# A change to a kernel

A Trainium2 kernel in raw Bass. Each change is traced through the code before it is run; then its result is given, and at the end why.

## The inputs

From the reference program:

~~~python
D_MODEL = 1024
BATCH = 1
SEQ = 256
DEPTH = 2
GRID_W = 64
CTX_LEN = 256
N_MIXERS = 4
GROUP_W = D_MODEL // N_MIXERS
MIX_W = N_MIXERS * GROUP_W
HEAD_DIM = 64
N_FOURIER = GROUP_W // HEAD_DIM
N_DIFF = GROUP_W // HEAD_DIM
DIFF_QK = HEAD_DIM // 2
DIFF_V = HEAD_DIM
N_NA = GROUP_W // HEAD_DIM
NA_KH_MAX = 8
NA_KW = 16
N_GMLP = GROUP_W // HEAD_DIM
CHUNK = 128
D_FF = 2816
CONV_W = 3
ROPE_BASE = 10000.0
Q_BLOCK = 128
EPS = 1e-6
IN_W = GROUP_W + 3 * GROUP_W + 3 * GROUP_W + 2 * GROUP_W
N_MIXERS_2 = 3
D_FF_2 = 4 * D_MODEL
NORM_EPS = 1e-6
DN_K_HEADS = 8
DN_V_HEADS = 16
DN_HEAD_K = 128
DN_HEAD_V = 128
DN_GROUP = DN_V_HEADS // DN_K_HEADS
DN_K_DIM = DN_K_HEADS * DN_HEAD_K
DN_V_DIM = DN_V_HEADS * DN_HEAD_V
DN_QKV_DIM = 2 * DN_K_DIM + DN_V_DIM
DN_IN_DIM = DN_QKV_DIM + DN_V_DIM + 4 * DN_V_HEADS
SHORT_CONV = 5
DN_CHUNK = 64
GLA_HEADS = 4
GLA_K_DIM = D_MODEL // 2
GLA_V_DIM = D_MODEL
GLA_HEAD_K = GLA_K_DIM // GLA_HEADS
GLA_HEAD_V = GLA_V_DIM // GLA_HEADS
def setup_inputs(seed=0):
    out = dict(first_inputs(seed))
    for name, value in second_inputs(seed + 1).items():
        if name != "x":
            out[name + "_2"] = value
    return out
def setup_inputs(seed=0):
    import zlib
    import numpy as np
    out = dict(_drawn_inputs(seed))
    spreads = {}
    factors = {'g_mix': 8.0,
     'g_ffn': 5.98,
     'diff_qn': 8.0,
     'diff_kn': 8.0,
     'diff_subln': 38.549,
     'na_qn': 8.0,
     'na_kn': 8.0,
     'na_rpb': 64.0,
     'gmlp_norm': 8.0,
     'gmlp_b': 8.0,
     'ffn_conv_b': 6.5,
     'norm_mix_g_2': 6.658,
     'norm_ffn_g_2': 17.456,
     'dn_norm_g_2': 26.63,
     'gla_gate_b2_2': 6.503,
     'gla_norm_g_2': 48.032}
    for name, (base, spread) in spreads.items():
        noise = np.random.default_rng([zlib.crc32(name.encode()), seed]).standard_normal(out[name].shape)
        drawn = base * np.exp(spread * noise) if base else spread * noise
        out[name] = jnp.asarray(drawn.astype(out[name].dtype))
    for name, factor in factors.items():
        out[name] = (out[name] * factor).astype(out[name].dtype)
    return out
~~~

## The kernel

This version passes the check below. Parts that the changes do not touch are left out, as marked.

~~~python
import math
from contextlib import ExitStack
import numpy as np
import concourse.bass as bass
from concourse import mybir
F32 = mybir.dt.float32
ALU = mybir.AluOpType
ACT = mybir.ActivationFunctionType
AX = mybir.AxisListType
D = 1024
KT = D // 128
SEQ = 256
TOK = 2 * SEQ
DEPTH = 2
GRID_W = 64
EPS = 1e-6
RING = 4
CHUNK_COLS = 256
CHUNK = KT * CHUNK_COLS
D_FF = 2816
FT = D_FF // 128
PAIRS = FT // 2
D_FF2 = 4096
FT2 = D_FF2 // 128
# ... lines 25 to 32 left out
    at, out = 0, {}
# ... lines 34 to 45 left out
VEC = _offsets(VEC_SIZES)
C1_SIZES = [("blk32", 128), ("blk64", 128), ("rope", 128), ("cos", 256), ("sin", 256), ("dft_n", 1024),
            ("dft_c", 128), ("dft_s", 128), ("namask", 64)]
C1 = _offsets(C1_SIZES)
# ... lines 50 to 62 stand in the diff
    ctx = ExitStack()
    with ctx:
        def sb(name, cols):
            return ctx.enter_context(nc.sbuf_tensor(name, [128, cols], F32))
# ... lines 67 to 69 left out
        x_sb = sb("x_sb", KT * TOK)
        h_sb = sb("h_sb", KT * TOK)
        arena = sb("arena", 28672)
        vec = sb("vec", VEC["end"])
# ... lines 74 to 90 stand in the diff
        def v(name, n=1, at=0):
            return vec[:, VEC[name] + at:VEC[name] + at + n]
# ... lines 93 to 98 left out
        def spread(ap, n, axis):
            ap = ap.unsqueeze(axis)
            shape = list(ap.shape)
            shape[axis] = n
            return ap.to_broadcast(shape)
        P = area(0, 18 * 512, s=18)
# ... lines 105 to 116 left out
        act1 = area(0, FT * 512, k=FT)
        Z = area(FT * 512, 2048, q=4)
# ... lines 119 to 125 stand in the diff
                    scores_ready max_ready exp_done weights_ready wt_psum wt_ready o_ready o_copied
                    sub_sq sub_sum sub_rinv y_ready
                    z_init conv_done sig_tanh act_ready x_done""")
        slot_sem = [S[f"slot{i}"] for i in range(RING)]
        n_chunks = t["stream"].shape[0]
        at = {"chunk": 0, "result": 0}
        sched = {}
        def plan(name, chunks, results):
            sched[name] = (at["chunk"], at["result"])
            at["chunk"] += chunks
# ... lines 136 to 144 stand in the diff
        if BLOCKS == 2:
            plan_second(plan)
# ... lines 147 to 149 left out
        second = SecondBlock(B) if BLOCKS == 2 else None
# ... lines 151 to 203 stand in the diff
                    rho = 2 * c + half
                    if rho >= 4:
                        pe.wait_ge(S["bank_free"], r0 + rho - 3)
                    slot = (n0 + c) % RING
                    if c in TOKEN_MAJOR:
# ... lines 209 to 214 stand in the diff
                    else:
# ... lines 216 to 222 stand in the diff
                for g in range(groups):
                    arrived(pe, n)
                    for half in range(2):
                        rho = 2 * cp + half
                        if g == 0 and rho >= 4:
                            pe.wait_ge(S["bank_free"], r0 + rho - 3)
                        k_products(pe, bank(rho % 4)[:, 0:tok],
# ... lines 230 to 237 stand in the diff
                dve.wait_ge(S["products"], 2 * (n0 + cp * groups + groups - 1) + half + 1)
# ... lines 239 to 247 stand in the diff
                g = u0 + u
                if u >= 2:
                    pe.wait_ge(S["exp_done"], g - 1)
                keys = P[:, (4 if kind == "diff" else 10) + hd // 2, st * SEQ:TOK]
                queries = P[:, (2 if kind == "diff" else 8) + hd // 2, st * SEQ + qt * 128:st * SEQ + qt * 128 + 128]
                width, count = (32, 2) if kind == "diff" else (64, 1)
                for c in range(count):
                    p = (hd % 2) * 64 + c * 32
                    ins = pe.matmul(bank(2 * (u % 2) + c)[:, 0:TOK - st * SEQ], queries[p:p + width], keys[p:p + width],
                                    start=True, stop=True)
                ins.then_inc(S["scores_ready"], 1)
# ... lines 259 to 269 left out
            def values(u):
# ... lines 271 to 275 left out
                nk = 4 - 2 * st
                vs = 6 if kind == "diff" else 12
# ... lines 278 to 325 stand in the diff
                g = u0 + u
# ... lines 327 to 336 left out
            def copy_wt(u):
# ... lines 338 to 342 left out
                nk = 4 - 2 * st
                act.copy(WT[:, u % 2, 0:nk, :], bank(4 + u % 2)[:, 0:nk * 128].rearrange("p (k q) -> p k q", k=nk))\
                   .then_inc(S["wt_ready"], 1)
            n = len(units)
# ... lines 347 to 356 stand in the diff
                kind, st, hd, qt = units[u]
# ... lines 358 to 413 left out
        def pe_mixers1(pe, li):
# ... lines 415 to 455 left out
            for i in range(2):
# ... lines 457 to 462 stand in the diff
            return act.activation(dst, dst, ACT.Exp, scale=-0.5)
        def act_mixers1(act, li):
            n0, r0 = sched[f"1in{li}"]
# ... lines 466 to 575 left out
            dve.drain().then_inc(S["y_ready"], 1)
# ... lines 577 to 583 stand in the diff
                    rho = 2 * c + half
                    free = r0 + rho - 3
# ... lines 586 to 599 stand in the diff
            with act.Fori(0, PAIRS) as j:
                for q in range(4):
                    act.wait_ge(S["products"], 4 * j + (2 * n0 + q + 1))
                    if q == 0:
                        act.wait_ge(S["act_ready"], j + (PAIRS * li + 1))
                    col = VEC[f"conv{li}"] + 4 * q
# ... lines 606 to 610 left out
        def dve_ffn1(dve, li):
            streams = 2 if li < DEPTH - 1 else 1
            tok = streams * SEQ
            with dve.Fori(0, PAIRS) as j:
# ... lines 615 to 628 left out
                dve.tensor_scalar(e, e, 0.5, 0.5, ALU.mult, ALU.add)
# ... lines 630 to 666 stand in the diff
        def _(sp):
            for n in range(RING):
                sp.dma_start(ring[:, n * CHUNK:(n + 1) * CHUNK], t["stream"][n]).then_inc(slot_sem[n], 16)
# ... lines 670 to 682 left out
        def _(act):
# ... lines 684 to 689 left out
            def load_nab(li):
                rpb = t["rpb"]
                for hd in range(4):
                    for qt in range(2):
                        for r in range(2):
                            row = 7 - (2 * qt + r)
                            off = ((li * 4 + hd) * GRID_W * RPB_H + row) * RPB_W + 15
                            src = bass.AP(tensor=rpb.tensor, offset=off,
# ... lines 698 to 701 left out
            act.activation(silu_c[:, :], v("c", 4 * KT), ACT.Tanh, scale=0.5).then_inc(S["silu_tanh"], 1)
# ... lines 703 to 715 stand in the diff
        @block.vector
        def _(dve):
            dve.memset(eps, EPS)
# ... lines 719 to 734 stand in the diff
# ... lines 735 to 737 left out
        def _(pe):
            pe.wait_ge(S["loaded_vec"], 48)
# ... lines 740 to 751 stand in the diff
        @block.gpsimd
        def _(pool):
# ... lines 754 to 757 left out
QKV_CHUNKS = 16
Z_CHUNKS = 8
DN_HEADS = 16
UP2_CHUNKS = D_FF2 // CHUNK_COLS
# ... lines 762 to 764 left out
ORDER = ((2, 3, 0, 1), (3, 2, 1, 0))
LAST = (DELTA_C - 1, 0)
def plan_second(plan):
    plan("2qkv", QKV_CHUNKS, 2 * QKV_CHUNKS)
    plan("2z", Z_CHUNKS, 2 * Z_CHUNKS)
    plan("2out0", OUT_CHUNKS * 2, KT)
    plan("2up0", UP2_CHUNKS, 2 * UP2_CHUNKS)
# ... lines 772 to 778 stand in the diff
    plan("2down1", OUT_CHUNKS * 4, KT)
# ... lines 780 to 786 stand in the diff
# ... lines 787 to 796 left out
        area = self.b["area"]
# ... lines 798 to 808 left out
# ... lines 809 to 815 stand in the diff
            for c in range(RING):
                b["arrived"](pe, n0 + c, i)
                for half in range(2):
                    rho = 2 * c + half
# ... lines 820 to 826 stand in the diff
            for i in range(4):
                ins = pe.matmul(self.b["bank"](4 + i), self.b["ones"][:, :], self.buf[i], start=True, stop=True)
# ... lines 829 to 834 left out
    def dve_norms(self, dve, inst, batches, src, scalar):
        for g in range(batches):
            part = src[:, 2048 * g:2048 * (g + 1)]
            dve.drain()
            dve.tensor_tensor(self.b["area"](24576, 2048), part, part, ALU.mult).then_inc(self.S2["l_sq"], 1)
            dve.wait_ge(self.S2["l_rinv"], inst + g + 1)
            dve.scalar_tensor_tensor(part, part, scalar(g), self.b["area"](26624, 2048), ALU.mult, ALU.mult)
        dve.drain()
# ... lines 843 to 850 stand in the diff
# ... lines 851 to 876 left out
        b, T, bank, ident = self.b, self.S2, self.b["bank"], self.b["ident"]
# ... lines 878 to 936 left out
    def act_delta(self, act):
        b, S, T = self.b, self.b["S"], self.S2
        bank = b["bank"]
        n0, r0 = b["sched"]["2qkv"]
# ... lines 941 to 959 left out
        act.activation(self.t1, self.t1, ACT.Ln, bias=1.0)
# ... lines 961 to 970 left out
        with act.Fori(0, 4) as i:
            for c in range(4):
                for d in range(2):
                    S_, M, AT, QE, KTL, D_, DT, Y = self.buf[8 * d:8 * d + 8]
# ... lines 975 to 978 left out
                for d in range(2):
                    DT = self.buf[8 * d + 6]
                    act.wait_ge(T[f"dt_psum{d}"], 4 * i + (c + 1))
                    act.copy(DT, bank(4 * d)).then_inc(T[f"dt_ready{d}"], 1)
                for d in range(2):
                    Y = self.buf[8 * d + 7]
# ... lines 985 to 991 stand in the diff
                act.wait_ge(S["products"], 4 * j + (2 * n0 + q + 1))
                if q == 0:
                    act.wait_ge(T["z_ready"], j + 1)
                act.activation(Z[:, q, :], bank(q), ACT.Tanh, scale=0.5).then_inc(T["z_tanh"], 1)
    def pool_delta(self, pool):
# ... lines 997 to 999 left out
        with pool.Fori(0, 4) as i:
# ... lines 1001 to 1006 left out
            for c in range(4):
                for d in range(2):
                    S_, M, AT, QE, KTL, D_, DT, Y = self.buf[8 * d:8 * d + 8]
# ... lines 1010 to 1020 left out
                    pool.tensor_tensor(at, at, self.b["spread"](self.tri(d), 4, 1), ALU.mult)
# ... lines 1022 to 1024 left out
                        pool.tensor_tensor(qe, qe, self.b["spread"](q, 2, 1), ALU.mult)
                    pool.drain().then_inc(T[f"masked{d}"], 1)
    def dve_delta(self, dve):
        b, S, T = self.b, self.b["S"], self.S2
        bank, spread, small, vec = b["bank"], b["spread"], b["small"], b["vec"]
# ... lines 1030 to 1053 left out
        rows = self.gates[:, 640:704]
# ... lines 1055 to 1072 left out
        with dve.Fori(0, 4) as i:
# ... lines 1074 to 1080 stand in the diff
            for q in range(4):
# ... lines 1082 to 1091 left out
        bank, spread, small = b["bank"], b["spread"], b["small"]
# ... lines 1093 to 1126 left out
            dve.scalar_tensor_tensor(heads(D_), heads(D_), -1.0, spread(b["ident"][:, :], 4, 1), ALU.mult, ALU.add)\
# ... lines 1128 to 1165 left out
        area, h_sb = self.b["area"], self.b["h_sb"]
# ... lines 1167 to 1169 left out
        self.go = area(8192, 2048, m=8)
# ... lines 1171 to 1181 left out
    def pe_gla(self, pe):
        b, S, T = self.b, self.b["S"], self.S2
# ... lines 1184 to 1190 stand in the diff
            for half in range(2):
                rho = 2 * c + half
                if r0 + rho >= 4:
                    pe.wait_ge(S["bank_free"], r0 + rho - 3)
                if 4 <= c < 8:
# ... lines 1196 to 1200 left out
                    ins.then_inc(S["products"], 1)
# ... lines 1202 to 1208 stand in the diff
# ... lines 1209 to 1268 left out
        for hd in range(4):
            for vt in range(2):
                ins = pe.matmul(bank(4, 2)[:, hd * 256:(hd + 1) * 256], b["ones"][:, :], sq[:, hd, vt, :],
# ... lines 1272 to 1278 stand in the diff
        self.gla_views()
        n0, r0 = b["sched"]["2gla"]
        for rho in range(2 * GLA_CHUNKS):
# ... lines 1282 to 1300 left out
        act.activation(L, L, ACT.Ln, bias=1.0).then_inc(T["lg_ln"], 1)
# ... lines 1302 to 1337 left out
    def dve_gla(self, dve):
        b, S, T = self.b, self.b["S"], self.S2
        bank, spread, small = b["bank"], b["spread"], b["small"]
        self.gla_views()
        n0, r0 = b["sched"]["2gla"]
# ... lines 1343 to 1360 left out
        dve.scalar_tensor_tensor(b["area"](10240, 4096), b["area"](10240, 4096), 0.0, b["area"](21504, 4096),
                                 ALU.min, ALU.subtract)
# ... lines 1363 to 1403 left out
                        dve.tensor_tensor(heads(AT), scores, spread(b["ident"][:, :], 4, 1), ALU.mult)\
# ... lines 1405 to 1430 left out
        go = b["area"](8192, 2048)
        dve.tensor_tensor(b["area"](21504, 2048), go, go, ALU.mult).then_inc(T["or_sq"], 1)
# ... lines 1433 to 1436 left out
                                     b["area"](23552, 1024, h=4), ALU.mult, ALU.mult)
# ... lines 1438 to 1450 stand in the diff
        with act.Fori(0, UP2_CHUNKS // 2) as j:
            for q in range(4):
# ... lines 1453 to 1466 stand in the diff
        b["pe_norm"](pe, 4)
        self.pe_delta(pe)
# ... lines 1469 to 1487 stand in the diff
        self.views()
        act.wait_ge(T["arena_free"], 1)
        act.dma_start(b["x"][:, :, SEQ:TOK], t["ctx2"].rearrange("p (k c) -> p k c", k=KT)).then_inc(T["loaded_c2"], 16)
        act.dma_start(self.c2[:, :], t["c2"]).then_inc(T["loaded_c2"], 16)
        act.dma_start(self.kst[:, 0:512], t["w_ab"]).then_inc(T["loaded_c2"], 16)
        act.dma_start(b["small"][:, 64:96], t["a_log"]).then_inc(T["loaded_c2"], 16)
# ... lines 1494 to 1513 stand in the diff
        self.pool_delta(pool)
        if LAYERS2 == 2:
            self.pool_gla(pool)
    def dve(self, dve):
# ... lines 1518 to 1536 stand in the diff
    j, i = np.indices((128, 128))
# ... lines 1538 to 1570 left out
def _chunks(wt):
    K, N = wt.shape
    groups = -(-K // D)
    if groups * D != K:
        full = np.zeros((groups * D, N), wt.dtype)
        full[:K] = wt
        wt = full
    a = wt.reshape(groups, KT, 128, N // CHUNK_COLS, CHUNK_COLS).transpose(3, 0, 2, 1, 4)
    return a.reshape(-1, 128, CHUNK)
# ... lines 1580 to 1591 left out
    tok = np.arange(SEQ)
# ... lines 1593 to 1601 left out
    norm = 1.0 / math.sqrt(SEQ * HEAD)
# ... lines 1603 to 1610 left out
def layout(i, BLOCKS=2):
# ... lines 1612 to 1619 stand in the diff
        stream.append(_chunks(up))
# ... lines 1621 to 1623 left out
    for li in range(DEPTH):
# ... lines 1625 to 1628 left out
        dq, dk, nq, nk = (rep(i[n][li]) for n in ("diff_qn", "diff_kn", "na_qn", "na_kn"))
        vecs += [_cols(i["b_ada"][li]), _cols(i["g_mix"][li]), _cols(i["g_ffn"][li]), conv,
                 dq, dq, dk, dk, nq, nq, nk, nk, rep(i["diff_subln"][li]), _cols(i["gmlp_norm"][li])]
    for li in range(DEPTH):
# ... lines 1633 to 1662 left out
~~~

## The check

Each version is built for the chip and then run in the instruction-level simulator with its race detector on. The run must end, and the outputs must be finite and agree with the reference within bounds. A version can fail by a data race, a semaphore race, a deadlock, NaN or inf, wrong values, a read of memory that it has not written, or a refusal by the build. The simulator fills memory that was never written with NaN and refuses most reads of bytes that still belong to an earlier tile.

## Change 1, to the kernel above

~~~diff
--- before.py
+++ after.py
@@ -50,13 +50,13 @@
 D1_SIZES = [("lam0", 128), ("lam1", 128), ("ws0", 512), ("ws1", 512), ("gb0", 256), ("gb1", 256)]
 D1 = _offsets(D1_SIZES)
 ADA_CHUNKS = 6 * D // CHUNK_COLS
-ADA_GROUPS = ADA_CHUNKS // 2
 IN1_CHUNKS = 9
 OUT_CHUNKS = D // CHUNK_COLS
 UP_CHUNKS = 2 * D_FF // CHUNK_COLS
 FT_GROUPS = -(-FT // KT)
-BLOCK1_CHUNKS = ADA_CHUNKS + IN1_CHUNKS + OUT_CHUNKS + UP_CHUNKS + OUT_CHUNKS * FT_GROUPS
-NEXT_ADA = ("1ada1", "2ada0")
+MIX_ADA = 2 * D // CHUNK_COLS
+ADA_PARTS = {"ada_first": (0, MIX_ADA), "ada_next0": (MIX_ADA, 2 * ADA_CHUNKS),
+             "ada_next1": (2 * ADA_CHUNKS, 3 * ADA_CHUNKS), "ada_last": (3 * ADA_CHUNKS, 4 * ADA_CHUNKS)}
 SLOT_ORDER = "fourier q k v q k v u v"
 TOKEN_MAJOR = (0, 3, 6, 8)
 def build_program(nc, t, out, BLOCKS=2):
@@ -74,17 +74,20 @@
         ones = sb("ones", 128)
         ident = sb("ident", 128)
         silu_c = sb("silu_c", 4 * KT)
-        mods = sb("mods", 96)
-        amul = sb("amul", 4 * KT)
+        silu_w = sb("silu_w", 2 * KT * 32)
+        rows = sb("rows", 512)
+        sel = sb("sel", 2)
+        mods = sb("mods", 4 * 96)
+        amul = sb("amul", 4 * 4 * KT)
         rinv = sb("rinv", TOK)
         small = sb("small", 128)
         psum = ctx.enter_context(nc.psum_tensor("psum", [128, 8 * 512], F32))
         w = ring[:, :].rearrange("p (r k c) -> p r k c", r=RING, k=KT)
         x = x_sb[:, :].rearrange("p (k t) -> p k t", k=KT)
         h = h_sb[:, :].rearrange("p (k t) -> p k t", k=KT)
-        silu = silu_c[:, :].rearrange("p (b k s) -> p b k s", b=2, k=KT)
-        mod = mods[:, :].rearrange("p (m s) -> p m s", s=2)
-        a_mul = amul[:, :].rearrange("p (n k s) -> p n k s", n=2, k=KT)
+        silu = silu_w[:, :].rearrange("p (b k s) -> p b k s", b=2, k=KT)
+        mod = mods[:, :].rearrange("p (l m s) -> p l m s", l=4, s=2)
+        a_mul = amul[:, :].rearrange("p (l n k s) -> p l n k s", l=4, n=2, k=KT)
         eps = small[:, 0:1]
         def bank(b, n=1):
             return psum[:, b * 512:(b + n) * 512]
@@ -119,7 +122,7 @@
         ZE = area(FT * 512 + 2048, 1024, q=2)
         assert FT * 512 + 3072 <= 20480
         S = sems("""slot0 slot1 slot2 slot3 products bank_free loaded_vec loaded_x loaded_c1 loaded_nab
-                    silu_tanh silu_ready ada_copied ada_turned next_copied next_turned mods_ready stored
+                    silu_tanh silu_ready ada_copied ada_turned mods_ready stored
                     n_sq n_sum n_rinv n_normed h_ready
                     g_in g_tanh g_done qk_sq qk_sum qk_rinv qk_normed rot_ready qk_ready lam_in lam_exp
                     f_cols f_copied f_rows gm_sq gm_rinv gm_ready gm_prod gm_done
@@ -136,9 +139,10 @@
             at["result"] += results
         for li in range(DEPTH):
             if li == 0:
-                plan("1ada0", ADA_CHUNKS, 0)
+                plan("ada_first", MIX_ADA, 0)
             plan(f"1in{li}", IN1_CHUNKS, 2 * IN1_CHUNKS)
-            plan(NEXT_ADA[li], ADA_CHUNKS, 0)
+            first, end = ADA_PARTS[f"ada_next{li}"]
+            plan(f"ada_next{li}", end - first, 0)
             plan(f"1out{li}", OUT_CHUNKS, KT)
             plan(f"1up{li}", UP_CHUNKS, 2 * UP_CHUNKS)
             plan(f"1down{li}", OUT_CHUNKS * FT_GROUPS, KT)
@@ -151,53 +155,65 @@
         def arrived(pe, n, extra=None):
             value = 16 * (n // RING + 1)
             pe.wait_ge(slot_sem[n % RING], value if extra is None else 16 * extra + value)
-        def k_products(pe, out_ap, lhs, rhs, nk=KT, first=True, last=True):
+        def k_products(pe, out_ap, lhs, rhs, nk=KT, first=True, last=True, ready=None):
             for k in range(nk):
+                if ready is not None:
+                    pe.wait_ge(S["h_ready"], ready + k + 1)
                 ins = pe.matmul(out_ap, lhs(k), rhs(k), start=first and k == 0, stop=last and k == nk - 1)
             ins.then_inc(S["products"], 1)
-        def pe_ada(pe, name, blk, inst):
-            n0, _ = sched[name]
-            if inst == 0:
+        def ada_at(name, i):
+            first, end = ADA_PARTS[name]
+            return sched[name][0] + i, first + i
+        def pe_ada(pe, name, i):
+            n, a = ada_at(name, i)
+            if a == 0:
                 pe.wait_ge(S["silu_ready"], 1)
-            def turn(g):
-                pe.wait_ge(S["ada_copied"], ADA_GROUPS * inst + g + 1)
-                rows = h_sb[0:2, 512 * (g % 2):512 * (g % 2) + 512]
-                for m in range(4):
-                    ins = pe.transpose(bank(6)[:, 2 * (4 * g + m):2 * (4 * g + m) + 2], rows[:, 128 * m:128 * (m + 1)],
-                                       ident[0:2, 0:2])
-                ins.then_inc(S["ada_turned"], 1)
-            for g in range(ADA_GROUPS):
-                if g >= 2:
-                    pe.wait_ge(S["ada_copied"], ADA_GROUPS * inst + g - 1)
-                for c in range(2):
-                    n = n0 + 2 * g + c
-                    arrived(pe, n)
-                    for half in range(2):
-                        for k in range(half * KT // 2, (half + 1) * KT // 2):
-                            ins = pe.matmul(bank(4 + g % 2)[0:2, c * 256:(c + 1) * 256], silu[:, blk, k, :],
-                                            w[:, n % RING, k, :], start=k == 0, stop=k == KT - 1)
-                        ins.then_inc(S["products"], 1)
-                if g >= 1:
-                    turn(g - 1)
-            turn(ADA_GROUPS - 1)
-        def act_ada(act, name, inst):
-            n0, _ = sched[name]
-            for g in range(ADA_GROUPS):
-                act.wait_ge(S["products"], 2 * n0 + 4 * (g + 1))
-                if g >= 2:
-                    act.wait_ge(S["ada_turned"], ADA_GROUPS * inst + g - 1)
-                act.copy(h_sb[0:2, 512 * (g % 2):512 * (g % 2) + 512], bank(4 + g % 2)[0:2, :])\
-                   .then_inc(S["ada_copied"], 1)
-        def pe_norm(pe, k):
-            pe.wait_ge(S["n_sq"], k + 1)
+            else:
+                pe_turn(pe, a - 1)
+            arrived(pe, n)
+            for half in range(2):
+                for j in range(4):
+                    k = 4 * half + j
+                    ins = pe.matmul(bank(7)[32 * j:32 * (j + 1), 0:256], silu[:, a // (2 * ADA_CHUNKS), k, :],
+                                    w[:, n % RING, k, :], start=half == 0, stop=half == 1)
+                ins.then_inc(S["products"], 1)
+        def turned(l, m0=0, m1=48):
+            at = 256 + 96 * (l % 2)
+            return bank(7)[:, at + 2 * m0:at + 2 * m1]
+        def pe_turn(pe, a):
+            pe.wait_ge(S["ada_copied"], a + 1)
+            l, c = divmod(a, ADA_CHUNKS)
+            for m in range(2):
+                ins = pe.matmul(turned(l, 2 * c + m, 2 * c + m + 1), rows[:, 256 * (a % 2) + 128 * m:256 * (a % 2) + 128 * (m + 1)],
+                                sel[:, :], start=True, stop=True)
+            ins.then_inc(S["ada_turned"], 1)
+        def pe_ada_all(pe, name):
+            first, end = ADA_PARTS[name]
+            for i in range(end - first):
+                pe_ada(pe, name, i)
+            pe_turn(pe, end - 1)
+        def act_ada(act, name, i):
+            n, a = ada_at(name, i)
+            act.wait_ge(S["products"], 2 * (n + 1))
+            if a >= 2:
+                act.wait_ge(S["ada_turned"], a - 1)
+            act.copy(rows[:, 256 * (a % 2):256 * (a % 2) + 256], bank(7)[:, 0:256]).then_inc(S["ada_copied"], 1)
+        def act_ada_all(act, name):
+            first, end = ADA_PARTS[name]
+            for i in range(end - first):
+                act_ada(act, name, i)
+        def pe_norm_part(pe, k, kt, cols):
+            pe.wait_ge(S["n_sq"], KT * k + kt + 1)
+            ins = pe.matmul(bank(5)[:, 0:cols], ones[:, :], h[:, kt, 0:cols], start=kt == 0, stop=kt == KT - 1)
+            if kt == KT - 1:
+                ins.then_inc(S["n_sum"], 1)
+        def pe_norm(pe, k, cols=TOK):
             for kt in range(KT):
-                ins = pe.matmul(bank(5), ones[:, :], h[:, kt, :], start=kt == 0, stop=kt == KT - 1)
-            ins.then_inc(S["n_sum"], 1)
+                pe_norm_part(pe, k, kt, cols)
         def in1_tokens(li, c):
             return SEQ if li == DEPTH - 1 and c in (1, 4, 7) else TOK
         def pe_in1(pe, li):
             n0, r0 = sched[f"1in{li}"]
-            pe.wait_ge(S["h_ready"], KT * (2 * li + 1))
             for c in range(IN1_CHUNKS):
                 arrived(pe, n0 + c)
                 for half in range(2):
@@ -209,6 +225,8 @@
                         for tt in range(2):
                             tok = half * SEQ + tt * 128
                             for k in range(KT):
+                                if rho == 0 and tt == 0:
+                                    pe.wait_ge(S["h_ready"], KT * 2 * li + k + 1)
                                 ins = pe.matmul(bank(rho % 4)[:, tt * 256:(tt + 1) * 256], h[:, k, tok:tok + 128],
                                                 w[:, slot, k, :], start=k == 0, stop=k == KT - 1)
                         ins.then_inc(S["products"], 1)
@@ -216,7 +234,7 @@
                         tok = in1_tokens(li, c)
                         k_products(pe, bank(rho % 4)[:, 0:tok], lambda k: w[:, slot, k, half * 128:(half + 1) * 128],
                                    lambda k: h[:, k, 0:tok])
-        def pe_residual(pe, name, src, groups, kts, tok):
+        def pe_residual(pe, name, src, groups, kts, tok, norm=None):
             n0, r0 = sched[name]
             n = n0
             for cp in range(OUT_CHUNKS):
@@ -230,8 +248,12 @@
                                    lambda k: w[:, n % RING, k, half * 128:(half + 1) * 128],
                                    lambda k: src[:, g * KT + k, 0:tok],
                                    nk=min(KT, kts - g * KT), first=g == 0, last=g == groups - 1)
+                        if norm is not None and g == groups - 1 and rho >= 1:
+                            pe_norm_part(pe, norm, rho - 1, tok)
                     n += 1
-        def dve_residual(dve, name, groups, gate, streams):
+            if norm is not None:
+                pe_norm_part(pe, norm, KT - 1, tok)
+        def dve_residual(dve, name, groups, gate, streams, l, norm=False):
             n0, r0 = sched[name]
             for rho in range(KT):
                 cp, half = divmod(rho, 2)
@@ -239,9 +261,12 @@
                 for s in range(streams):
                     part = x[:, rho, s * SEQ:(s + 1) * SEQ]
                     ins = dve.scalar_tensor_tensor(part, bank(rho % 4)[:, s * SEQ:(s + 1) * SEQ],
-                                                   mod[:, gate * KT + rho, s:s + 1], part, ALU.mult, ALU.add)
+                                                   mod[:, l, gate * KT + rho, s:s + 1], part, ALU.mult, ALU.add)
                 ins.then_inc(S["bank_free"], 1)
-            dve.drain()
+                dve.drain()
+                if norm:
+                    part = x[:, rho, 0:streams * SEQ]
+                    dve.tensor_tensor(h[:, rho, 0:streams * SEQ], part, part, ALU.mult).then_inc(S["n_sq"], 1)
         def pe_attention(pe, li, units, u0):
             def scores(u):
                 kind, st, hd, qt = units[u]
@@ -278,48 +303,29 @@
                 p = (hd % 2) * 64
                 for k in range(nk):
                     kt = 2 * st + k
-                    ins = pe.matmul(bank(6)[p:p + 64, 0:128],
-                                    P[:, vs + kt // 2, (kt % 2) * 256 + hd * 64:(kt % 2) * 256 + hd * 64 + 64],
+                    ins = pe.matmul(bank(6)[:, 0:128],
+                                    P[:, vs + kt // 2, (kt % 2) * 256 + (hd // 2) * 128:(kt % 2) * 256 + (hd // 2) * 128 + 128],
                                     WT[:, u % 2, k, :], start=k == 0, stop=k == nk - 1)
                 ins.then_inc(S["o_ready"], 1)
             n = len(units)
+            ada = f"ada_next{li}"
+            scores(0)
             for u in range(n + 2):
-                if u < n:
-                    scores(u)
+                if u + 1 < n:
+                    scores(u + 1)
+                adas = next_ada_at(li, u, n)
+                for i in adas[:1]:
+                    pe_ada(pe, ada, i)
                 if 1 <= u <= n:
                     transposes(u - 1)
                 if u >= 2:
                     values(u - 2)
-                for idx in next_ada_at(u, n):
-                    pe_next_ada(pe, li, idx)
-            pe_next_ada(pe, li, ADA_CHUNKS)
-        def next_ada_at(u, units):
-            per = -(-ADA_CHUNKS // units)
-            return range(min(per * u, ADA_CHUNKS), min(per * (u + 1), ADA_CHUNKS))
-        def pe_next_ada(pe, li, idx):
-            n = sched[NEXT_ADA[li]][0] + idx
-            at = ADA_CHUNKS * li + idx
-            rows, turned = bank(7)[0:2, 0:256], bank(7)[:, 256:352]
-            if idx >= 1:
-                pe.wait_ge(S["next_copied"], at)
-                for m in range(2):
-                    col = 4 * (idx - 1) + 2 * m
-                    ins = pe.transpose(turned[:, col:col + 2],
-                                       h_sb[0:2, 256 * ((idx - 1) % 2) + 128 * m:256 * ((idx - 1) % 2) + 128 * (m + 1)],
-                                       ident[0:2, 0:2])
-                ins.then_inc(S["next_turned"], 1)
-            if idx < ADA_CHUNKS:
-                arrived(pe, n)
-                for half in range(2):
-                    for k in range(half * KT // 2, (half + 1) * KT // 2):
-                        ins = pe.matmul(rows, silu[:, li, k, :], w[:, n % RING, k, :], start=k == 0, stop=k == KT - 1)
-                    ins.then_inc(S["products"], 1)
-        def act_next_ada(act, li, idx):
-            n = sched[NEXT_ADA[li]][0] + idx
-            act.wait_ge(S["products"], 2 * (n + 1))
-            if idx >= 2:
-                act.wait_ge(S["next_turned"], ADA_CHUNKS * li + idx - 1)
-            act.copy(h_sb[0:2, 256 * (idx % 2):256 * (idx % 2) + 256], bank(7)[0:2, 0:256]).then_inc(S["next_copied"], 1)
+                for i in adas[1:]:
+                    pe_ada(pe, ada, i)
+            pe_turn(pe, ADA_PARTS[ada][1] - 1)
+        def next_ada_at(li, u, units):
+            first, end = ADA_PARTS[f"ada_next{li}"]
+            return list(range(min(u, units) * (end - first) // units, min(u + 1, units) * (end - first) // units))
         def act_attention(act, li, units, u0):
             def exponentials(u):
                 kind, st, hd, qt = units[u]
@@ -347,10 +353,13 @@
             for u in range(n + 1):
                 if u < n:
                     exponentials(u)
+                adas = next_ada_at(li, u, n)
+                for i in adas[:1]:
+                    act_ada(act, f"ada_next{li}", i)
                 if u >= 1:
                     copy_wt(u - 1)
-                for idx in next_ada_at(u, n):
-                    act_next_ada(act, li, idx)
+                for i in adas[1:]:
+                    act_ada(act, f"ada_next{li}", i)
         def dve_attention(dve, li, units, u0):
             neg_lam = small[:, 4:5]
             def maxima(u):
@@ -457,6 +466,8 @@
                 ins = pe.matmul(bank(4 + i), c1("blk64"), SCR[:, i * 512:(i + 1) * 512], start=True, stop=True)
             ins.then_inc(S["sub_sum"], 1)
             pe.wait_ge(S["y_ready"], li + 1)
+        def act_log_exp_set(act):
+            act.preload_act_table_set("natural_log_exp_and_others")
         def act_rsqrt(act, dst, src, scale):
             act.activation(dst, src, ACT.Ln, bias=eps, scale=scale)
             act.drain()
@@ -577,7 +588,6 @@
         def pe_ffn1(pe, li):
             tok = TOK if li < DEPTH - 1 else SEQ
             n0, r0 = sched[f"1up{li}"]
-            pe.wait_ge(S["h_ready"], KT * (2 * li + 2))
             def up(i, c):
                 arrived(pe, n0 + c, i)
                 for half in range(2):
@@ -586,14 +596,14 @@
                     pe.wait_ge(S["bank_free"], free if i is None else 2 * RING * i + free)
                     k_products(pe, bank(rho % 4)[:, 0:tok],
                                lambda k: w[:, (n0 + c) % RING, k, half * 128:(half + 1) * 128],
-                               lambda k: h[:, k, 0:tok])
+                               lambda k: h[:, k, 0:tok], ready=KT * (2 * li + 1) if rho == 0 else None)
             with pe.Fori(0, UP_CHUNKS // RING) as i:
                 for c in range(RING):
                     up(i, c)
             for c in range(UP_CHUNKS // RING * RING, UP_CHUNKS):
                 up(None, c)
             pe.wait_ge(S["act_ready"], PAIRS * (li + 1) + 1)
-            pe_residual(pe, f"1down{li}", act1, FT_GROUPS, FT, tok)
+            pe_residual(pe, f"1down{li}", act1, FT_GROUPS, FT, tok, 2 if li == 0 else None)
         def act_ffn1(act, li):
             tok = TOK if li < DEPTH - 1 else SEQ
             n0, r0 = sched[f"1up{li}"]
@@ -630,37 +640,39 @@
                 dve.drain()
                 dve.tensor_tensor(act1[:, bass.ds(2 * j, 2), 0:tok], e, Z[:, 2:4, 0:tok], ALU.mult)\
                    .then_inc(S["act_ready"], 1)
-            dve_residual(dve, f"1down{li}", FT_GROUPS, 5, streams)
-        def act_norm(act, k, part):
-            act.wait_ge(S["n_sum"], k + 1)
-            act_rsqrt(act, rinv[:, :], bank(5), 1.0 / D).then_inc(S["n_rinv"], 1)
+            dve_residual(dve, f"1down{li}", FT_GROUPS, 5, streams, li, li == 0)
+        def act_norm(act, use, l, part, norm=None, streams=2):
+            if norm is not None:
+                act_log_exp_set(act)
+                act.wait_ge(S["n_sum"], norm + 1)
+                act_rsqrt(act, rinv[:, 0:streams * SEQ], bank(5)[:, 0:streams * SEQ], 1.0 / D).then_inc(S["n_rinv"], 1)
             for kt in range(KT):
-                act.wait_ge(S["n_normed"], KT * k + kt + 1)
-                for s in range(2):
+                act.wait_ge(S["n_normed"], KT * use + kt + 1)
+                for s in range(streams):
                     hp = h[:, kt, s * SEQ:(s + 1) * SEQ]
-                    ins = act.activation(hp, hp, ACT.Identity, scale=a_mul[:, part, kt, s:s + 1],
-                                         bias=mod[:, 3 * part * KT + kt, s:s + 1])
+                    ins = act.activation(hp, hp, ACT.Identity, scale=a_mul[:, l, part, kt, s:s + 1],
+                                         bias=mod[:, l, 3 * part * KT + kt, s:s + 1])
                 ins.then_inc(S["h_ready"], 1)
-        def dve_norm(dve, k):
-            dve.drain()
-            dve.tensor_tensor(h_sb[:, :], x_sb[:, :], x_sb[:, :], ALU.mult).then_inc(S["n_sq"], 1)
-            dve.wait_ge(S["n_rinv"], k + 1)
+        def dve_squares(dve):
             for kt in range(KT):
-                dve.tensor_tensor(h[:, kt, :], x[:, kt, :], rinv[:, :], ALU.mult).then_inc(S["n_normed"], 1)
-        def dve_mods(dve, k, bias, gains):
-            if k in (1, 2):
-                dve.wait_ge(S["next_turned"], ADA_CHUNKS * k)
-                turned = bank(7)[:, 256:352]
-            else:
-                dve.wait_ge(S["ada_turned"], ADA_GROUPS * (1 + k // 3))
-                turned = bank(6)[:, 0:96]
-            dve.tensor_tensor(mod, turned.rearrange("p (m s) -> p m s", s=2), spread(v(bias, 48), 2, 2), ALU.add)
-            dve.drain()
-            for i, g in enumerate(gains):
-                dve.tensor_scalar(a_mul[:, i, :, :], mod[:, (1 + 3 * i) * KT:(2 + 3 * i) * KT, :], 1.0, None, ALU.add)
-                dve.drain()
-                dve.tensor_tensor(a_mul[:, i, :, :], a_mul[:, i, :, :], spread(v(g, KT), 2, 2), ALU.mult)
-            dve.drain().then_inc(S["mods_ready"], 1)
+                dve.tensor_tensor(h[:, kt, :], x[:, kt, :], x[:, kt, :], ALU.mult).then_inc(S["n_sq"], 1)
+        def dve_norm(dve, norm=None, streams=2):
+            if norm is not None:
+                dve.wait_ge(S["n_rinv"], norm + 1)
+            for kt in range(KT):
+                dve.tensor_tensor(h[:, kt, 0:streams * SEQ], x[:, kt, 0:streams * SEQ], rinv[:, 0:streams * SEQ],
+                                  ALU.mult).then_inc(S["n_normed"], 1)
+        def dve_mods(dve, l, bias, m0, m1):
+            dve.wait_ge(S["ada_turned"], l * ADA_CHUNKS + m1 // 2)
+            dve.tensor_tensor(mod[:, l, m0:m1, :], turned(l, m0, m1).rearrange("p (m s) -> p m s", s=2),
+                              spread(v(bias, m1 - m0, m0), 2, 2), ALU.add)
+            dve.drain()
+        def dve_gain(dve, l, part, g):
+            a = a_mul[:, l, part, :, :]
+            dve.tensor_scalar(a, mod[:, l, (1 + 3 * part) * KT:(2 + 3 * part) * KT, :], 1.0, None, ALU.add)
+            dve.drain()
+            dve.tensor_tensor(a, a, spread(v(g, KT), 2, 2), ALU.mult)
+            dve.drain()
         B.update(locals())
         block = ctx.enter_context(nc.Block())
         @block.sync
@@ -703,13 +715,14 @@
             load_nab(0)
             for li in range(DEPTH):
                 if li == 0:
-                    act_ada(act, "1ada0", 0)
-                act.wait_ge(S["mods_ready"], li + 1)
-                if li > 0:
+                    act_ada_all(act, "ada_first")
+                    act.wait_ge(S["mods_ready"], 1)
+                else:
                     load_nab(li)
-                act_norm(act, 2 * li, 0)
+                act_norm(act, 2 * li, li, 0, 2 * li)
                 act_mixers1(act, li)
-                act_norm(act, 2 * li + 1, 1)
+                act.wait_ge(S["mods_ready"], 2 + li)
+                act_norm(act, 2 * li + 1, li, 1, 2 * li + 1, 2 if li < DEPTH - 1 else 1)
                 act_ffn1(act, li)
             if second:
                 second.act(act)
@@ -719,16 +732,34 @@
             dve.drain().then_inc(S["act_ready"], 1)
             dve.wait_ge(S["silu_tanh"], 1)
             dve.tensor_scalar(silu_c[:, :], silu_c[:, :], 0.5, 0.5, ALU.mult, ALU.add)
-            dve.drain()
-            dve.tensor_tensor(silu_c[:, :], silu_c[:, :], v("c", 4 * KT), ALU.mult).then_inc(S["silu_ready"], 1)
+            dve.memset(silu_w[:, :], 0.0)
+            dve.tensor_reduce(sel[:, :], ident[:, :].rearrange("p (j c) -> p c j", j=4)[:, 0:2, :], AX.X, ALU.add)
+            dve.drain()
+            dve.tensor_tensor(silu[:, :, :, 0:2], silu_c[:, :].rearrange("p (b k s) -> p b k s", b=2, k=KT),
+                              v("c", 4 * KT).rearrange("p (b k s) -> p b k s", b=2, k=KT), ALU.mult)\
+               .then_inc(S["silu_ready"], 1)
             dve.wait_ge(S["loaded_x"], 16)
+            dve_squares(dve)
+            dve_mods(dve, 0, "b_ada0", 0, 2 * KT)
+            dve_gain(dve, 0, 0, "g_mix0")
+            dve.drain().then_inc(S["mods_ready"], 1)
             for li in range(DEPTH):
                 streams = 2 if li < DEPTH - 1 else 1
-                dve_mods(dve, li, f"b_ada{li}", (f"g_mix{li}", f"g_ffn{li}"))
                 dve_norm(dve, 2 * li)
                 dve_mixers1(dve, li)
-                dve_residual(dve, f"1out{li}", 1, 2, streams)
-                dve_norm(dve, 2 * li + 1)
+                if li == 0:
+                    dve_mods(dve, 0, "b_ada0", 2 * KT, 48)
+                    dve_gain(dve, 0, 1, "g_ffn0")
+                    dve_mods(dve, 1, "b_ada1", 0, 48)
+                    dve_gain(dve, 1, 0, "g_mix1")
+                    dve_gain(dve, 1, 1, "g_ffn1")
+                else:
+                    dve_mods(dve, 2, "ada_b_20", 0, 48)
+                    dve_gain(dve, 2, 0, "norm_mix_20")
+                    dve_gain(dve, 2, 1, "norm_ffn_20")
+                dve.drain().then_inc(S["mods_ready"], 1)
+                dve_residual(dve, f"1out{li}", 1, 2, streams, li, True)
+                dve_norm(dve, 2 * li + 1, streams)
                 dve_ffn1(dve, li)
             if second:
                 second.dve(dve)
@@ -740,12 +771,14 @@
             for li in range(DEPTH):
                 tok = TOK if li < DEPTH - 1 else SEQ
                 if li == 0:
-                    pe_ada(pe, "1ada0", 0, 0)
-                pe_norm(pe, 2 * li)
+                    for i in range(MIX_ADA):
+                        if i == MIX_ADA - 2:
+                            pe_norm(pe, 0)
+                        pe_ada(pe, "ada_first", i)
+                    pe_turn(pe, MIX_ADA - 1)
                 pe_in1(pe, li)
                 pe_mixers1(pe, li)
-                pe_residual(pe, f"1out{li}", y, 1, KT, tok)
-                pe_norm(pe, 2 * li + 1)
+                pe_residual(pe, f"1out{li}", y, 1, KT, tok, 2 * li + 1)
                 pe_ffn1(pe, li)
             if second:
                 second.pe(pe)
@@ -772,7 +805,7 @@
     plan("2down0", OUT_CHUNKS * 4, KT)
     if LAYERS2 == 1:
         return
-    plan("2ada1", ADA_CHUNKS, 0)
+    plan("ada_last", ADA_CHUNKS, 0)
     plan("2gla", GLA_CHUNKS, 2 * GLA_CHUNKS)
     plan("2out1", OUT_CHUNKS, KT)
     plan("2up1", UP2_CHUNKS, 2 * UP2_CHUNKS)
@@ -780,7 +813,6 @@
 class SecondBlock:
     def __init__(self, b):
         self.b = b
-        self.norm1, self.mods1 = 7, 3
         self.c2 = b["sb"]("c2", C2["end"])
         self.gates = b["sb"]("gates", 6 * 128)
         self.kst = b["sb"]("kst", 1024)
@@ -809,7 +841,7 @@
     def lev(self, d, level):
         at = C2[f"lev{d}"] + 128 * level
         return self.c2[:, at:at + 128]
-    def pe_tiles(self, pe, name, chunks, tok):
+    def pe_tiles(self, pe, name, chunks, tok, use):
         b = self.b
         n0, r0 = b["sched"][name]
         with pe.Fori(0, chunks // RING) as i:
@@ -820,7 +852,7 @@
                     pe.wait_ge(b["S"]["bank_free"], 2 * RING * i + (r0 + rho - 3))
                     b["k_products"](pe, b["bank"](rho % 4)[:, 0:tok],
                                     lambda k: b["w"][:, (n0 + c) % RING, k, half * 128:(half + 1) * 128],
-                                    lambda k: b["h"][:, k, 0:tok])
+                                    lambda k: b["h"][:, k, 0:tok], ready=KT * use if rho == 0 else None)
     def pe_norms(self, pe, inst, batches):
         for g in range(batches):
             pe.wait_ge(self.S2["l_sq"], inst + g + 1)
@@ -843,8 +875,7 @@
     def pe_delta(self, pe):
         b, S, T = self.b, self.b["S"], self.S2
         bank, h = b["bank"], b["h"]
-        pe.wait_ge(S["h_ready"], KT * 5)
-        self.pe_tiles(pe, "2qkv", QKV_CHUNKS, TOK)
+        self.pe_tiles(pe, "2qkv", QKV_CHUNKS, TOK, 4)
         pe.wait_ge(T["loaded_c2"], 80)
         wab = self.kst[:, 0:512].rearrange("p (k c) -> p k c", k=KT)
         for tt in range(4):
@@ -985,7 +1016,7 @@
                     act.wait_ge(T[f"vn{d}"], 4 * i + (c + 1))
                     act.copy(Y, bank(4 * d)).then_inc(T[f"vr{d}"], 1)
         self.act_norms(act, 4, 4, 1.0 / 128)
-        b["act_norm"](act, 5, 0)
+        b["act_norm"](act, 5, 2, 0)
         n0, r0 = b["sched"]["2z"]
         with act.Fori(0, Z_CHUNKS // 2) as j:
             for q in range(4):
@@ -1074,7 +1105,7 @@
             for c in range(4):
                 self.dve_delta_step(dve, i, c)
         self.dve_norms(dve, 4, 4, b["arena"][:, 8192:16384], lambda g: b["v"]("dn_norm"))
-        b["dve_norm"](dve, 5)
+        b["dve_norm"](dve)
         n0, r0 = b["sched"]["2z"]
         dve.drain().then_inc(T["z_ready"], 1)
         with dve.Fori(0, Z_CHUNKS // 2) as j:
@@ -1184,7 +1215,6 @@
         bank, h, w, ident = b["bank"], b["h"], b["w"], b["ident"]
         self.gla_views()
         n0, r0 = b["sched"]["2gla"]
-        pe.wait_ge(S["h_ready"], KT * (self.norm1 + 1))
         for c in range(GLA_CHUNKS):
             b["arrived"](pe, n0 + c)
             slot = (n0 + c) % RING
@@ -1202,7 +1232,7 @@
                 else:
                     tok = TOK if c < 4 else SEQ
                     b["k_products"](pe, bank(rho % 4)[:, 0:tok], lambda k: w[:, slot, k, half * 128:(half + 1) * 128],
-                                    lambda k: h[:, k, 0:tok])
+                                    lambda k: h[:, k, 0:tok], ready=KT * 7 if rho == 0 else None)
         pe.wait_ge(T["loaded_c2"], 80 + 48)
         wl = self.kst[:, 0:256].rearrange("p (k c) -> p k c", k=KT)
         for d in range(2):
@@ -1272,7 +1302,7 @@
                                 start=vt == 0, stop=vt == 1)
         ins.then_inc(T["or_sum"], 1)
         pe.wait_ge(T["oy_ready"], 1)
-        b["pe_residual"](pe, "2out1", self.go, 1, KT, SEQ)
+        b["pe_residual"](pe, "2out1", self.go, 1, KT, SEQ, 7)
     def act_gla(self, act):
         b, S, T = self.b, self.b["S"], self.S2
         bank = b["bank"]
@@ -1438,13 +1468,12 @@
         dve.drain()
         dve.tensor_tensor(go, go, b["area"](16384, 2048), ALU.mult)
         dve.drain().then_inc(T["oy_ready"], 1)
-        b["dve_residual"](dve, "2out1", 1, 2, 1)
-    def pe_ffn(self, pe, li, norm, tok):
+        b["dve_residual"](dve, "2out1", 1, 2, 1, 3, True)
+    def pe_ffn(self, pe, li, use, tok, norm=None):
         b, S, T = self.b, self.b["S"], self.S2
-        pe.wait_ge(S["h_ready"], KT * (norm + 1))
-        self.pe_tiles(pe, f"2up{li}", UP2_CHUNKS, tok)
+        self.pe_tiles(pe, f"2up{li}", UP2_CHUNKS, tok, use)
         pe.wait_ge(T["sq2"], UP2_CHUNKS // 2 * (li + 1))
-        b["pe_residual"](pe, f"2down{li}", b["area"](0, FT2 * 512, k=FT2), 4, FT2, tok)
+        b["pe_residual"](pe, f"2down{li}", b["area"](0, FT2 * 512, k=FT2), 4, FT2, tok, norm)
     def act_ffn(self, act, li, tok):
         b, S, T = self.b, self.b["S"], self.S2
         n0, r0 = b["sched"][f"2up{li}"]
@@ -1453,14 +1482,14 @@
                 act.wait_ge(S["products"], 4 * j + (2 * n0 + q + 1))
                 act.activation(b["arena"][:, bass.ds(2048 * j + 512 * q, tok)], b["bank"](q)[:, 0:tok], ACT.Relu)\
                    .then_inc(S["bank_free"], 1)
-    def dve_ffn(self, dve, li, tok, streams):
+    def dve_ffn(self, dve, li, tok, streams, norm=False):
         b, S, T = self.b, self.b["S"], self.S2
         n0, r0 = b["sched"][f"2up{li}"]
         with dve.Fori(0, UP2_CHUNKS // 2) as j:
             dve.wait_ge(S["bank_free"], 4 * j + (r0 + 4))
             a = b["arena"][:, bass.ds(2048 * j, 2048)].rearrange("p (q t) -> p q t", q=4)[:, :, 0:tok]
             dve.tensor_tensor(a, a, a, ALU.mult).then_inc(T["sq2"], 1)
-        b["dve_residual"](dve, f"2down{li}", 4, 5, streams)
+        b["dve_residual"](dve, f"2down{li}", 4, 5, streams, 2 + li, norm)
     def pe(self, pe):
         b, S = self.b, self.b["S"]
         self.views()
@@ -1469,19 +1498,14 @@
         for d in range(2):
             pe.wait_ge(self.S2[f"done{d}"], 17)
         self.pe_norms(pe, 4, 4)
-        b["pe_norm"](pe, 5)
-        pe.wait_ge(S["h_ready"], KT * 6)
-        self.pe_tiles(pe, "2z", Z_CHUNKS, TOK)
+        self.pe_tiles(pe, "2z", Z_CHUNKS, TOK, 5)
         pe.wait_ge(self.S2["z_ready"], Z_CHUNKS // 2 + 1)
-        b["pe_residual"](pe, "2out0", self.o, 2, 16, TOK)
-        b["pe_norm"](pe, 6)
-        self.pe_ffn(pe, 0, 6, TOK)
+        b["pe_residual"](pe, "2out0", self.o, 2, 16, TOK, 5)
+        self.pe_ffn(pe, 0, 6, TOK, 6)
         if LAYERS2 == 2:
-            b["pe_ada"](pe, "2ada1", 1, 1)
-            b["pe_norm"](pe, self.norm1)
+            b["pe_ada_all"](pe, "ada_last")
             self.pe_gla(pe)
-            b["pe_norm"](pe, self.norm1 + 1)
-            self.pe_ffn(pe, 1, self.norm1 + 1, SEQ)
+            self.pe_ffn(pe, 1, 8, SEQ)
     def act(self, act):
         b, S, T = self.b, self.b["S"], self.S2
         t = b["t"]
@@ -1494,20 +1518,20 @@
         act.dma_start(b["small"][:, 96:128], t["dt_bias"]).then_inc(T["loaded_c2"], 16)
         act.wait_ge(T["loaded_c2"], 80)
         act.wait_ge(S["mods_ready"], 3)
-        b["act_norm"](act, 4, 0)
+        b["act_norm"](act, 4, 2, 0, 4)
         self.act_delta(act)
-        b["act_norm"](act, 6, 1)
+        b["act_norm"](act, 6, 2, 1, 5)
         self.act_ffn(act, 0, TOK)
         if LAYERS2 == 2:
-            b["act_ada"](act, "2ada1", 1)
-            act.wait_ge(S["mods_ready"], self.mods1 + 1)
+            b["act_ada_all"](act, "ada_last")
+            act.wait_ge(S["mods_ready"], 4)
             act.wait_ge(T["arena_free"], 2)
             act.dma_start(self.kst[:, 0:256], t["w_low"]).then_inc(T["loaded_c2"], 16)
             act.dma_start(b["arena"][0:16, 19456:20480], t["gate_w2"]).then_inc(T["loaded_c2"], 16)
             act.dma_start(b["area"](18432, 1024), t["gate_b2"]).then_inc(T["loaded_c2"], 16)
-            b["act_norm"](act, self.norm1, 0)
+            b["act_norm"](act, 7, 3, 0, 6)
             self.act_gla(act)
-            b["act_norm"](act, self.norm1 + 1, 1)
+            b["act_norm"](act, 8, 3, 1, 7, 1)
             self.act_ffn(act, 1, SEQ)
     def pool(self, pool):
         self.views()
@@ -1518,19 +1542,22 @@
         b, S, T = self.b, self.b["S"], self.S2
         self.views()
         dve.drain().then_inc(T["arena_free"], 1)
-        b["dve_mods"](dve, 2, "ada_b_20", ("norm_mix_20", "norm_ffn_20"))
         dve.wait_ge(T["loaded_c2"], 80)
+        b["dve_squares"](dve)
         b["dve_norm"](dve, 4)
         self.dve_delta(dve)
-        b["dve_residual"](dve, "2out0", 2, 2, 2)
-        b["dve_norm"](dve, 6)
-        self.dve_ffn(dve, 0, TOK, 2)
+        b["dve_residual"](dve, "2out0", 2, 2, 2, 2, True)
+        b["dve_norm"](dve, 5)
+        self.dve_ffn(dve, 0, TOK, 2, True)
         if LAYERS2 == 2:
-            b["dve_mods"](dve, self.mods1, "ada_b_21", ("norm_mix_21", "norm_ffn_21"))
+            b["dve_mods"](dve, 3, "ada_b_21", 0, 48)
+            b["dve_gain"](dve, 3, 0, "norm_mix_21")
+            b["dve_gain"](dve, 3, 1, "norm_ffn_21")
+            dve.drain().then_inc(S["mods_ready"], 1)
             dve.drain().then_inc(T["arena_free"], 1)
-            b["dve_norm"](dve, self.norm1)
+            b["dve_norm"](dve, 6)
             self.dve_gla(dve)
-            b["dve_norm"](dve, self.norm1 + 1)
+            b["dve_norm"](dve, 7, 1)
             self.dve_ffn(dve, 1, SEQ, 1)
         dve.drain().then_inc(S["x_done"], 1)
 def _constants2():
@@ -1612,8 +1639,11 @@
     stream = []
     for li in range(DEPTH):
         if li == 0:
-            stream.append(_chunks(i["w_ada"][0]))
+            ada = _chunks(i["w_ada"][0])
+            stream.append(ada[:MIX_ADA])
         stream.append(_chunks(i["w_in"][li]))
+        if li == 0:
+            stream.append(ada[MIX_ADA:])
         stream.append(_chunks(i["w_ada"][1] if li == 0 else i["ada_w_2"][0]))
         stream.append(_chunks(i["w_out"][li]))
         up = i["ffn_up"][li].reshape(D, 2, PAIRS, 256).transpose(0, 2, 1, 3).reshape(D, 2 * D_FF)
~~~

### Trace

1. The diff, in order.
- Constants: `ADA_PARTS` splits modulation chunks into 0–8, 8–48, 48–72, 72–96.
- Buffers: `silu_w` (2·8·32), `rows` (512), `sel` (2), `mods`/`amul` with a layer index `l`.
- `next_*` semaphores go; four `plan` entries are renamed.
- `k_products` gains `ready` waits on `h_ready`.
- `pe_ada`, `pe_turn`, `act_ada`: bank 7, `ada_copied`, `ada_turned`.
- `pe_norm_part`, `pe_residual`, `dve_residual`: bank 5, `n_sq`, `h`.
- `pe_attention`: reordered scores, bank 6 widened to 128 partitions.
- `act_norm`, `dve_norm`, `dve_squares`, `dve_mods`, `dve_gain`: norm and use numbers, `mods_ready`.
- DVE setup, main loops, second block, host `layout` order.

2. Are the new modulation products legal and complete? `bank(7)[32 * j:32 * (j + 1), 0:256]` takes stationary `silu[:, blk, k, :]`, 128×32, so outputs start at partitions 0, 32, 64, 96. The Trainium skill's TensorE page admits those column tiles. With `start=half == 0`, quadrant j receives k=j, then k=4+j. The PSUM page says `first_mm` clears bits per bank × quadrant, leaving data, so the turned columns from 256 up survive. No other bank-7 matmul stands between the two halves. `sel[p, c]` sums `ident[p, 32*j + c]`, which is 1 where p%32 = c, and columns 2–31 of `silu_w` are zero after the memset and drain. `rows.T @ sel` therefore adds the four partial sums. The reads of `ident` follow `silu_tanh`; the load waits before that are left out. Values are sound.

3. Bank 7 space: chunk columns 0–255, `turned` at 256 + 96·(l%2), ending at 352 or 448, under 512. Blocks: `a // 48` gives 0 for l=0,1 and 1 for l=2,3. The stream order 8 chunks, `w_in`, 16 chunks, 24 chunks fits the plan. These agree.

4. Norm counts. `n_sq` rises by 8 for norms 0 (`dve_squares`), 1, 2, 3 (residuals), 4 (`dve_squares`), 5, 6, 7 (residuals). PE waits at `KT * k + kt + 1` for the same k. Norm 3 and norm 7 use 256 columns on all engines. Uses 0–8 on `n_normed` and `h_ready` match: 2qkv 4, 2z 5, up0 6, GLA 7 (`KT * 7`), up1 8. Can the residual and its norm deadlock? After rho's products, PE waits for square rho−1, which DVE issues after products rho−1, already incremented. For rho=7 the final part follows the loop. No cycle.

5. Squares overwrite `h[:, rho]` during a residual. Does PE still read `h`? The first residual wait on `products` comes after the up, in1, 2z or GLA matmuls, and the TensorE page states that MATMULs complete in program order. `dve_norm` overwrites squares only after `n_rinv`, which follows `n_sum`. Each x write is drained before squaring. After a norm, bank 5 is rewritten only after ACT's read of it led to `h_ready`. Closed.

6. Attention: `scores(u + 1)` needs `exp_done` up to unit u−1, and ACT does `exponentials(u-1)` one trip before. The first ada of a trip on PE pairs with ACT's after `exponentials(u)`; neither waits on a later step. The wider `values` slice, (hd//2)·128 for 128 columns, stays in 256. No hang.

7. Now the count of `ada_turned`. `pe_ada` has
`else: pe_turn(pe, a - 1)`, and each part ends with its own turn: `pe_turn(pe, MIX_ADA - 1)`, `pe_turn(pe, ADA_PARTS[ada][1] - 1)`, `pe_turn(pe, end - 1)`. Is the last chunk of a part turned twice?
- ada_first: a=0 turns nothing, a=1..7 turn 0..6, final turns 7. Total 8.
- ada_next0: a=8 is not 0, so chunk 7 is turned again; a=8..47 turn 7..46 (40), final turns 47. Total 49.
- ada_next1: a=48..71 turn 47..70 (24), final 71. Total 74.
- ada_last: a=72..95 turn 71..94 (24), final 95. Total 99.
Yes: three increments more than chunks. The repeated data are harmless, since `rows` half 1 still holds chunk 7, 47 or 71 and the results equal the old ones.

8. Does the surplus hurt ACT? `act_ada` waits for `a - 1`, which may now be met early, but it also waits for `products` of chunk a, which PE issues after `pe_turn(a-1)`. The reuse of `rows` remains ordered.

9. Does it hurt `dve_mods`? It waits `l * ADA_CHUNKS + m1 // 2`.
- l=0, 0:16: value 8, exact.
- l=0 and l=1 after mixers 0: 24 and 48, with 49 final. The threshold 48 falls after turn 46. However `pe_turn(47)` ends `pe_attention`, the `sub_sum` matmuls come after it, and DVE reaches `y_ready` only after the mixers; the printed part suggests order through that chain, though DVE's waits there are left out.
- l=2: 72 of 74, the same protection.
- l=3: 96 of 99. After `dve_ffn(dve, 0, TOK, 2, True)`, DVE goes straight to `dve_mods(dve, 3, "ada_b_21", 0, 48)`. Nothing of ada_last stands earlier in DVE's order; this wait is the only guard.

10. When is 96 reached? From 74, the 22nd turn of ada_last is needed. The turns are 71, 72, …, so the 22nd is turn 92, issued in `pe_ada` for a=93. PE then writes chunk 93 into `bank(7)[.., 0:256]`, turns 93, and so on through turn 95. DVE meanwhile reads `turned(3)`, columns 352–447 of bank 7, for m 0:48, including columns that turns 93–95 have yet to write. No printed wait holds PE back: `ada_copied` comes from ACT, which does not depend on this DVE read. So reads and writes of the same PSUM bytes lack order, and the bank conflicts as well; the PSUM page warns that TensorE writes against VectorE reads of one bank × quadrant raise a collision.

11. Remaining places: `mods_ready` values 1, 2, 3, 4 match their waits. `2z` reuses `rinv` from norm 4; x is untouched meanwhile, and uses of `rinv` inside the left-out delta lines cannot be judged.

12. Weighing: the early release at 96 holds on every schedule, since the surplus of three is fixed, provided the GLA layer runs as the planned `ada_last` implies. Stale m-columns would also spoil values, but the unordered access to bank 7 is met first. The forecast is a data race between PE's turns of chunks 93–95 and DVE's modulation read for the last layer.

Verdict before the run: it fails with a data race (chance of passing: 5 in 100).

### Result

The version failed with a data race.

~~~text
PsumBankConflict: PSUM bank conflict (core 0): DVE READ(psum) and the earlier PE WRITE(psum) both use PSUM bank 7, partitions 0-31, and nothing orders them: the earlier instruction is PE instruction #7505 and engine DVE is only synchronized with PE instructions through #7500.
Prior Instruction I-9972 :  PE Matmult out=[dt.float32@psum_set+3584:[[4096, 32], [1, 256]]] in=[dt.float32@ring_set+7168:[[8192, 128], [1, 256]], dt.float32@silu_w_set+384:[[512, 128], [1, 32]]] start_tensor_calc=False stop_tensor_calc=True tile_size=(128, 32) tile_position=(0, 0) 
Current Instruction I-4052 : DVE TensorTensor wait:S[ada_turned]>=96 out=[dt.float32@mods_set+288:[[384, 128], [1, 96]]] in=[dt.float32@psum_set+3936:[[4096, 128], [1, 96]], dt.float32@vec_set+598:[[825, 128], [1, 48], [0, 2]]] op=AluOpType.add 
~~~

## Trying a fix

Steps 7, 9 and 10 found this. I-4052 is layer 3's read in `dve_mods`, waiting `ada_turned` >= 96; I-9972 is a bank-7 product beyond the synchronized point. Three repeated turns release it early. Each part's first chunk must skip `pe_turn(pe, a - 1)`, making counts exact.

~~~diff
--- before.py
+++ after.py
@@ -169,5 +169,5 @@
             if a == 0:
                 pe.wait_ge(S["silu_ready"], 1)
-            else:
+            elif i > 0:
                 pe_turn(pe, a - 1)
             arrived(pe, n)
~~~

The part ends now count 8, 48, 72 and 96, so the wait for 96 covers turn 95, the last bank-7 write of `ada_last`. Skipping a boundary turn drops no needed wait, because the previous part's closing turn already waited on the same `ada_copied` count. Every printed threshold stays reachable, so no hang should follow. The remaining risk is a fault in the GLA layer or its feed-forward, which the stopped run had not completed. Chance of passing: 85 in 100.

The patched version passed the check.

The run confirms that the patched version passes, though it was not run on a chip. The patch cures the fault: the wait for 96 now covers the last turn of `ada_last`. It gives up nothing but three repeated turns and adds no wait. "must skip" is too strong, since waiting for the surplus total of 99 in layer 3 would also order that read. All parts call the one helper, so no other printed place needs mending.

## Why change 1 failed

A cumulative wait by itself orders a read after a write only if its threshold cannot be reached before that write is done; surplus increments that come earlier must be counted in the threshold. Before the change the lagging turns were guarded by a part's own index, `if g >= 1:` and `if idx >= 1:`, so each chunk was turned once. By the Trainium skill's PSUM page, overlapping TensorE write and VectorE read of one bank × quadrant can return wrong data on a chip; early reading also risks stale modulation.

The trace in hindsight. The forecast was right, and for the reported cause; steps 7, 9 and 10 decided it and hold. Step 12 is narrower than the message: it names as writers only the turns of chunks 93–95, which share bytes with the read, while the reported pair is a product matmul that shares only the bank, as step 10 had allowed.

Step 9's protection of the waits for 24, 48 and 72 rests partly on left-out DVE lines, and step 5's reuse of bank 5 likely does too. The passing run shows no fault from either in the patched version, where each chunk is turned once.

To carry over. When a loop that lags one step behind is split into parts, each closing its own last step, count the increments across the part boundaries and compare the running total with every cumulative wait.
